# A change to a kernel

A Trainium2 kernel in Tile. Each change is traced through the code before it is run; then its result is given, and at the end why.

## The inputs

From the reference program:

~~~python
D_MODEL = 1024
BATCH = 1
SEQ = 256
DEPTH = 2
CHUNK = 64
Q_BLOCK = 128
ROPE_THETA = 10000.0
EPS = 1e-6
A_HEADS = 4
A_HEAD_DIM = 64
A_WIDTH = A_HEADS * 2 * A_HEAD_DIM
B_HEADS = 8
B_HEAD_DIM = 64
B_WIDTH = B_HEADS * B_HEAD_DIM
IDX_HEADS = 4
IDX_DIM = 64
TOPK_MAX = 256
C_HEADS = 8
C_HEAD_DIM = 64
C_WIDTH = C_HEADS * C_HEAD_DIM
C_LEFT_CHUNKS = 8
REL_CLIP = 256
N_EXPERTS = 16
N_GROUPS = 4
EXPERTS_PER_GROUP = N_EXPERTS // N_GROUPS
TOP_K = 2
D_FF_EXPERT = 512
N_BRANCHES = 3
IN_SIZES = (
    A_WIDTH, A_WIDTH, A_WIDTH,
    B_WIDTH, B_HEAD_DIM, B_HEAD_DIM,
    IDX_HEADS * IDX_DIM, IDX_DIM, IDX_HEADS,
    C_WIDTH, C_WIDTH, C_WIDTH,
    N_BRANCHES * D_MODEL,
)
IN_COLS = sum(IN_SIZES)
kernel_name = "hybrid_gated_diff_dsa_chunkband_grouped_moe"
~~~

The reference program's inputs, by name, type and shape:

~~~text
x: float32 [1, 256, 1024]
c: float32 [1, 1024]
positions: int32 [1, 256]
norm1_g: float32 [2, 1024]
norm2_g: float32 [2, 1024]
w_mod: float32 [2, 1024, 6144]
b_mod: float32 [2, 6144]
w_in: float32 [2, 1024, 7108]
lambda_q1: float32 [2, 64]
lambda_k1: float32 [2, 64]
lambda_q2: float32 [2, 64]
lambda_k2: float32 [2, 64]
a_norm_g: float32 [2, 128]
c_rel_bias: float32 [2, 8, 513]
w_branch_a: float32 [2, 512, 1024]
w_branch_b: float32 [2, 512, 1024]
w_branch_c: float32 [2, 512, 1024]
w_out: float32 [2, 1024, 1024]
router_w: float32 [1024, 16]
router_b: float32 [16]
exp_w1: float32 [2, 16, 1024, 512]
exp_w3: float32 [2, 16, 1024, 512]
exp_w2: float32 [2, 16, 512, 1024]
final_g: float32 [1024]
~~~

## The kernel

This version passes the check below. Parts that the changes do not touch are left out, as marked.

~~~python
import math
from contextlib import ExitStack
import numpy as np
import concourse.bass as bass
import concourse.tile as tile
from concourse import mybir
from concourse.masks import make_identity
F32 = mybir.dt.float32
F32R = mybir.dt.float32r
BF16 = mybir.dt.bfloat16
I32 = mybir.dt.int32
AF = mybir.ActivationFunctionType
ALU = mybir.AluOpType
AX = mybir.AxisListType
PSUM = bass.MemoryType.PSUM
SP = mybir.EngineType.SP
POOL = mybir.EngineType.Pool
L = 2
D = 1024
T = 256
KT = D // 128
NE = 16
FF = 512
EPS = 1e-6
NEG = -1.0e30
PICKED = -3.0e30
LOWEST = -3.0e38
TWO_PI = 2.0 * math.pi
PI_A, PI_B, PI_C = 6.28125, 1.9350051879882812e-3, 3.01991598195675e-7
ROUND = 12582912.0
PI_SAFE = 3.1415925
COLS = {
    "bi": (2048, 452), "bq": (1536, 512), "aq": (0, 512), "ak": (512, 512), "av": (1024, 512),
    "cq": (2500, 512), "ck": (3012, 512), "cv": (3524, 512),
    "gA0": (4036, 512), "gA1": (4548, 512), "gB0": (5060, 512), "gB1": (5572, 512),
    "gC0": (6084, 512), "gC1": (6596, 512),
}
def _pack(parts):
    at, o = {}, 0
    for n, w in parts:
        at[n] = (o, o + w)
        o += w
    return at, o
SM, SM_W = _pack((("c", 8), ("inv", 32), ("lq", 4), ("lk", 4), ("bmod", 96), ("n1", 16), ("n2", 16), ("fg", 8),
                   ("rb", 16), ("ag", 2), ("rw", 128)))
KNOWN = {14: 0, 15: 1}
PLACES = {"M0": [14, 13], "M1": [15, 12], "M2": [0, 11], "M3": [1, 10], "L0": [2, 3], "L1": [4, 5], "L2": [6, 7],
          "L3": [8, 9]}
CAPS = {"M": (96, 32), "L": (64, 64)}
FIRST = [(i, w, h) for w in ("w1", "w3", "w2") for i in KNOWN for h in range(2)]
GROUPS = [["M0"], ["M1", "L0"], ["M2", "L1"], ["M3", "L2"], ["L3"]]
SEQ = ["M0", "M1", "L0", "M2", "L1", "M3", "L2", "L3"]
OH_AT = 1
WARM = 1
SCRIPT = "mmcmcmcmttcmcmcmcccccckckckckckccctpkuuuptpuhps"
REST_AT = 3
ORDER = ["gB0", "gB1", "bi", "bq", "cq", "ck", "cv", "aq", "ak", "gC0", "av", "gC1"]
RAW_BUFS = 6
LATE = ["x0", "x1", "x2"]
HALVES = ["h0", "h1", "h2", "h3"]
HALF_BUFS = 4
NEAR = 8
SPREAD, SPILL = 1, 1
MOD_PLAN = [{5:(0,4),6:(0,5),7:(0,6),9:(0,7),11:(0,8),13:(0,9),14:(0,10),15:(0,11),17:(1,0),18:(1,1),19:(1,2),21:(1,3),22:(1,4)},{1:(1,5),3:(1,6),5:(1,7),7:(1,8),9:(1,9),11:(1,10),13:(1,11)}]
MOD_ROWS = [{}, {}]
EDGE_MODS = []
N_SPLIT = 3
INNER = "FVTS"
IN_STEPS, OUT_STEPS = 4, 5
def expert_steps():
    steps, rest = [], []
    for at, name in enumerate(SEQ):
        for x in range(IN_STEPS):
            steps.append(("in", name, x))
            n = -(-len(rest) // (IN_STEPS - x))
            if x == IN_STEPS - 1 and at < len(SEQ) - 1:
                n = max(0, len(rest) - SPILL)
            steps += rest[:n]
            rest = rest[n:]
        rest += [("out", name, x) for x in range(OUT_STEPS)]
    return steps + rest
def beyond():
    caps = {i: cap for name, ids in PLACES.items() if name[0] in CAPS for i, cap in zip(ids, CAPS[name[0]])}
    return {i: caps[i] for i in sorted(caps) if i in KNOWN or 2 * T // (i + 1) > caps[i]}
def step_units(what, name, x):
    if what == "in":
        return [(i, ("w1", "w3")[x // 2], x % 2) for i in PLACES[name]]
    return [(i, "w2", x - 1) for i in PLACES[name]] if x in (1, 2) else []
def half_order(l):
    n = N_SPLIT if l == 0 else 0
    return ([(c, 0) for c in ORDER[:n]] + [(c, 1) for c in ORDER[:n]] + [(c, h) for c in ORDER[n:] for h in range(2)])
class Unit:
    __slots__ = ("src", "n", "key", "tile", "slot", "halves", "block", "halved", "rows", "rest", "layer", "wide")
    def __init__(self, key, src, n=512, block=None):
        self.key, self.src, self.n, self.block = key, src, n, block
        self.tile, self.slot, self.halves, self.halved = None, None, None, False
        self.rows, self.rest, self.layer, self.wide = False, None, 0, True
class Kernel:
    def __init__(self, ctx, tc, a):
        self.ctx, self.tc, self.a = ctx, tc, a
        self.nc = tc.nc
        self.g = ctx.enter_context(tc.tile_pool(name="g", bufs=1))
        self.ring = ctx.enter_context(tc.tile_pool(name="ring", bufs=1))
        self.ps = ctx.enter_context(tc.tile_pool(name="ps", bufs=1, space=PSUM))
        self.stream, self.issued = [], 0
        self.slots = [f"raw{i}" for i in range(RAW_BUFS)]
        self.parts = list(HALVES)
        self.e = None
# ... lines 109 to 115 left out
        self.sq = None
        self.ahead = 0
        self.l = 0
    def nm(self, s):
        self.n_names += 1
        return f"{s}{self.n_names}"
    def psum(self, tag):
        return self.ps.tile([128, 512], F32, tag=tag, name=self.nm(tag), bufs={"mm": 3, "t": 2, "y": 3}[tag])
    def t(self, pool, shape, dt, tag, bufs=1):
        return pool.tile(shape, dt, tag=tag, name=self.nm(tag), bufs=bufs)
    def add(self, key, src, n=512, block=None, split=True):
        u = Unit(key, src, n, block)
        self.stream.append(u)
        if split:
            self.preps += [(u, 0), (u, 1)]
        return u
# ... lines 132 to 156 left out
    def load(self, u, src, h):
        if u.wide:
            self.nc.sync.dma_start(u.tile[:, 2 * h:2 * h + 2, :u.n], src[:, 2 * h:2 * h + 2])
        else:
            self.nc.sync.dma_start(u.tile[:, :, 256 * h:256 * h + 256], src[:, :, 256 * h:256 * h + 256])
    def free(self, slot):
        self.slots.append(slot)
        self.pump()
    def raw(self, key):
        for u in self.stream:
            if u.key == key:
                assert u.tile is not None, key
                return u
        raise KeyError(key)
    def release(self, u):
        self.slots.append(u.slot)
        self.pump()
# ... lines 174 to 198 left out
    def split_to(self, u, h, ahead=2):
        want = self.preps.index((u, h))
        ahead = min(ahead, len(self.preps) - 1 - want, self.ahead)
        while self.prep_at <= want:
            assert self.prep_one(), u.key
        near = self.stream.index(u) + NEAR
        while self.prep_at <= want + ahead and self.stream.index(self.preps[self.prep_at][0]) <= near:
            if not self.prep_one():
                break
        return u.halves[h]
# ... lines 209 to 221 left out
        self.eps = t(g, [128, 1], F32, "eps")
        nc.vector.memset(self.eps, EPS)
        self.table(AF.Silu)
        self.ident = t(g, [128, 128], F32, "ident")
        make_identity(nc, self.ident)
        self.ones = t(g, [128, 128], F32, "ones")
# ... lines 228 to 234 left out
        self.slot = t(g, [128, 128], F32, "slot")
        nc.gpsimd.iota(self.slot, pattern=[[1, 128]], base=-1024, channel_multiplier=0,
                       allow_small_or_imprecise_dtypes=True)
# ... lines 238 to 246 left out
        self.scale = [[t(g, [128, 8], F32, f"sc{l}{j}") for j in range(2)] for l in range(L)]
    def cact_row(self):
        self.crow = self.t(self.w, [128, 4, T], F32, "yh", 3).rearrange("p a b -> p (a b)")
        self.nc.sync.dma_start(self.crow[0:1], self.a["crow"])
    def fill_row(self):
        nc = self.nc
        accs = [self.psum("t") for _ in range(2)]
        for h in range(2):
            nc.tensor.matmul(accs[h], self.ones[0:1], self.crow[0:1, 512 * h:512 * h + 512], start=True, stop=True)
        for h in range(2):
            nc.scalar.activation(self.crow[:, 512 * h:512 * h + 512], accs[h], AF.Silu)
    def fill_columns(self):
        nc = self.nc
        cs = self.t(self.w, [128, 8], F32, "cs")
        nc.scalar.activation(cs, self.S["c"], AF.Silu)
        self.cact = self.t(self.g, [128, 8, 32], F32, "cact")
        nc.vector.tensor_copy(self.cact, cs.unsqueeze(2).to_broadcast([128, 8, 32]))
    def lambdas(self):
        nc, g, t = self.nc, self.g, self.t
        S = self.S
        lp = t(self.w, [128, 8], F32, "lp")
        le = lp[:, 4:8]
        nc.vector.tensor_mul(lp[:, 0:4], S["lq"], S["lk"])
        acc = self.psum("t")
        nc.tensor.matmul(acc[:, :4], self.ones, lp[:, 0:4], start=True, stop=True)
        nc.vector.tensor_copy(le, acc[:, :4])
        yield
        nc.scalar.activation(le, le, AF.Exp)
        self.nlam = t(g, [128, 2], F32, "nlam")
        self.ag = t(g, [128, 2], F32, "ag")
        for l in range(L):
            lam_init = 0.8 - 0.6 * math.exp(-0.3 * l)
            nc.vector.scalar_tensor_tensor(self.nlam[:, l:l + 1], le[:, 2 * l + 1:2 * l + 2], -lam_init,
                                           le[:, 2 * l:2 * l + 1], op0=ALU.add, op1=ALU.subtract)
            nc.vector.tensor_scalar(self.ag[:, l:l + 1], S["ag"][:, l:l + 1], 1.0 - lam_init, None, op0=ALU.mult)
        yield
    def angles(self):
        nc = self.nc
        room = self.t(self.ring, [128, 5, 64], F32, LATE[0])
        ang, turns, quarter, wrap = [room[:, i].rearrange("p (a b) -> p a b", a=2) for i in range(4)]
        posf = room[:, 4, 0:2]
        nc.vector.tensor_copy(posf, self.posi)
        nc.vector.tensor_mul(ang, posf.unsqueeze(2).to_broadcast([128, 2, 32]),
                             self.S["inv"].unsqueeze(1).to_broadcast([128, 2, 32]))
        nc.vector.tensor_scalar(turns, ang, 1.0 / TWO_PI, ROUND, op0=ALU.mult, op1=ALU.add)
        nc.vector.tensor_scalar(turns, turns, ROUND, None, op0=ALU.subtract)
        for c in (PI_A, PI_B, PI_C):
            nc.vector.scalar_tensor_tensor(ang, turns, -c, ang, op0=ALU.mult, op1=ALU.add)
        nc.vector.tensor_scalar(quarter, ang, math.pi / 2, None, op0=ALU.add)
        nc.vector.tensor_scalar(wrap, quarter, math.pi, -TWO_PI, op0=ALU.is_gt, op1=ALU.mult)
        nc.vector.tensor_add(quarter, quarter, wrap)
        for v in (ang, quarter):
            nc.vector.tensor_scalar(v, v, PI_SAFE, -PI_SAFE, op0=ALU.min, op1=ALU.max)
        return quarter, ang
    def rotary(self, quarter, ang):
        nc = self.nc
        self.cos = self.t(self.g, [128, 2, 64], F32, "cos")
        self.sin = self.t(self.g, [128, 2, 64], F32, "sin")
        nc.scalar.activation(self.cos[:, :, 0:32], quarter, AF.Sin)
        nc.scalar.activation(self.sin[:, :, 32:64], ang, AF.Sin)
        nc.vector.tensor_copy(self.cos[:, :, 32:64], self.cos[:, :, 0:32])
        nc.vector.tensor_scalar(self.sin[:, :, 0:32], self.sin[:, :, 32:64], -1.0, None, op0=ALU.mult)
    def mod_matmul(self, l, c, tag="mm"):
        nc = self.nc
        acc = self.psum(tag)
        for h in range(2):
            u = self.raw(("mod", l, c, h))
            for q in range(4):
                nc.tensor.matmul(acc[32 * q:32 * q + 32], self.cact[:, 4 * h + q, :], u.tile[:, q, :],
                                 start=(h == 0), stop=(h == 1), tile_position=(0, 32 * q), skip_group_check=True)
            self.release(u)
        return acc
    def mod_copy(self, acc):
        sb = self.t(self.w, [128, 512], F32, "modsb", 2)
        self.nc.scalar.copy(sb, acc)
        return sb
    def mod_finish(self, l, c, sb):
        nc = self.nc
        tp = self.psum("t")
        for b in range(4):
            nc.tensor.transpose(tp[:, 128 * b:128 * b + 128], sb[:, 128 * b:128 * b + 128], self.ident)
        j, k0 = divmod(4 * c, 8)
        nc.vector.tensor_reduce(self.mod[l][:, j, k0:k0 + 4],
                                tp.rearrange("p (b q r) -> p b q r", b=4, q=4)[:, :, :, 0], axis=AX.X, op=ALU.add)
        self.mod_bias(l, j, k0, 4)
    def mod_rows(self, l, i, blocks=(0, 1)):
        nc = self.nc
        j, k0 = divmod(2 * i, 8)
        u = self.raw(("modt", l, i))
        v = u.tile.rearrange("p (b a) k -> p b (a k)", b=2)
        for b in blocks:
            nc.vector.scalar_tensor_tensor(v[:, b], v[:, b], 1.0, self.crow, op0=ALU.mult, op1=ALU.mult,
                                           accum_out=self.mod[l][:, j, k0 + b:k0 + b + 1])
        if 1 in blocks:
            self.release(u)
            self.mod_bias(l, j, k0, 2)
    def mod_bias(self, l, j, k0, n):
        nc = self.nc
        out = self.mod[l][:, j, k0:k0 + n]
        o = SM["bmod"][0] + 48 * l + 8 * j + k0
        nc.vector.tensor_add(out, out, self.sm[:, o:o + n])
        if j in (1, 4):
            o = SM["n1" if j == 1 else "n2"][0] + 8 * l + k0
            nc.vector.scalar_tensor_tensor(self.scale[l][j // 4][:, k0:k0 + n], out, 1.0, self.sm[:, o:o + n],
                                           op0=ALU.add, op1=ALU.mult)
    def mod_chunk(self, l, c, tag="mm"):
        self.mod_finish(l, c, self.mod_copy(self.mod_matmul(l, c, tag)))
    def table(self, func):
        self.nc.scalar.activation(self.junk, self.eps, func)
    def sum_squares(self, acc, k, router=False):
        for _ in self.squares(acc, k, router):
            pass
    def squares(self, acc, k, router=False):
        nc = self.nc
        for tt in range(2 if router else 0):
            nc.tensor.matmul(acc[:, 17 * tt:17 * tt + 16], self.xT[:, k, 128 * tt:128 * tt + 128], self.srw[:, k],
                             start=(k == 0 and tt == 0), stop=(k == KT - 1), skip_group_check=True)
        sq = self.t(self.g, [128, T], F32, "uv", 4)
        nc.scalar.activation(sq, self.xT[:, k], AF.Square)
        yield
        for tt in range(2):
            nc.tensor.matmul(acc[:, 17 * tt + 16:17 * tt + 17], sq[:, 128 * tt:128 * tt + 128], self.ones[:, 0:1],
                             start=(k == 0 and tt == 0 and not router), stop=(k == KT - 1), skip_group_check=True)
        yield
    def rstd(self, acc):
        nc = self.nc
        r = self.t(self.g, [128, 2], F32, "rst")
        nc.scalar.activation(r, acc[:, :34].rearrange("p (a e) -> p a e", a=2)[:, :, 16], AF.Sqrt, bias=self.eps,
                             scale=1.0 / D)
        nc.vector.reciprocal(r, r)
        return r
    def spread(self, r, tag):
        nc = self.nc
        std = self.t(self.g, [128, T], F32, "uv", 4)
        for tt in range(2):
            nc.vector.tensor_scalar(std[:, 128 * tt:128 * tt + 128], self.ident, r[:, tt:tt + 1], None, op0=ALU.mult)
        ps = self.psum(tag)
        nc.tensor.matmul(ps[:, :T], self.ones, std, start=True, stop=True)
        return ps[:, :T]
    def router_terms(self, l):
        nc = self.nc
        rw = self.S["rw"].rearrange("p (k e) -> p k e", k=KT)
        self.srw = self.t(self.w, [128, KT, 16], F32, "srw")
        nc.vector.tensor_tensor(self.srw, rw, self.scale[l][1].unsqueeze(2).to_broadcast([128, KT, 16]), op=ALU.mult)
        self.srs = srs = self.t(self.g, [128, T], F32, "uv", 4)[:, :128]
        nc.vector.tensor_tensor(srs.rearrange("p (k e) -> p k e", k=KT), rw, self.mod[l][:, 3].unsqueeze(2).to_broadcast([128, KT, 16]), op=ALU.mult)
    def router_shift(self):
        nc = self.nc
        tp = self.psum("t")
        nc.tensor.matmul(tp[:, :128], self.ones, self.srs, start=True, stop=True)
        self.cst = self.t(self.g, [128, 16], F32, "cst")
        nc.vector.tensor_reduce(self.cst, tp[:, :128].rearrange("p (k e) -> p e k", k=KT), axis=AX.X, op=ALU.add)
    def modulate(self, rstd, scale, shift):
        nc = self.nc
        self.uh = self.t(self.g, [128, KT, T], F32R, "uh")
        self.ul = self.t(self.g, [128, KT, T], F32R, "ul")
        vs = {}
        def high(k):
            v = vs[k] = self.t(self.g, [128, T], F32, "uv", 4)
            nc.vector.scalar_tensor_tensor(v, self.xT[:, k], scale[:, k:k + 1], rstd, op0=ALU.mult, op1=ALU.mult)
            nc.scalar.activation(self.uh[:, k], v, AF.Identity, bias=shift[:, k:k + 1])
        def low(k):
            nc.vector.scalar_tensor_tensor(self.ul[:, k], vs[k], shift[:, k:k + 1], self.uh[:, k].bitcast(F32),
                                           op0=ALU.add, op1=ALU.subtract)
        for k0 in range(0, KT, 2):
            for f in (high, low):
                for k in (k0, k0 + 1):
                    f(k)
            yield
    def modulate_whole(self, rstd, scale, shift):
        nc = self.nc
        self.u = self.t(self.g, [128, KT, T], F32, "uh")
        for k in range(KT):
            v = self.t(self.g, [128, T], F32, "uv", 4)
            nc.vector.scalar_tensor_tensor(v, self.xT[:, k], scale[:, k:k + 1], rstd, op0=ALU.mult, op1=ALU.mult)
            nc.scalar.activation(self.u[:, k], v, AF.Identity, bias=shift[:, k:k + 1])
            yield 1
    def u_parts(self):
        return [[x[:, k] for k in range(KT)] for x in (self.uh, self.ul)]
    def by_token(self, key, outs, fine=False):
        nc = self.nc
        for h in range(2):
            u = self.raw((*key, h))
            for q in range(2):
                hi, lo = self.split_to(u, q)
# ... lines 432 to 442 left out
            yield
    def by_channel(self, key, outs, mh, ml, done=None, tick=lambda: None, fine=False):
        nc = self.nc
        def part(b, q, h, hi, lo):
            o = outs[b // 2][:, T * (b % 2):T * (b % 2) + T]
            cs = slice(128 * b, 128 * b + 128)
            for k in range(2):
                kk = 4 * h + 2 * q + k
                nc.tensor.matmul(o, hi[:, k, cs], mh[kk], start=(kk == 0 and b % 2 == 0), stop=False,
                                 skip_group_check=True)
                nc.tensor.matmul(o, hi[:, k, cs], ml[kk], start=False, stop=False, skip_group_check=True)
                nc.tensor.matmul(o, lo[:, k, cs], mh[kk], start=False, stop=(kk == 7), skip_group_check=True)
        for h in range(2):
# ... lines 456 to 470 left out
            yield
    def rope(self, ps, tt, n):
        nc = self.nc
        nh = n // 64
# ... lines 475 to 484 left out
        return r, s
    def to_channels(self, r, dst, tt, scale=1.0):
        nc = self.nc
        tp = self.psum("t")
        for b in range(4):
            nc.tensor.transpose(tp[:, 128 * b:128 * b + 128], r[:, 128 * b:128 * b + 128], self.ident)
        nc.scalar.mul(dst[:, :, 128 * tt:128 * tt + 128], tp.rearrange("p (b q) -> p b q", b=4), scale)
    def post_rope(self, outs):
        rs = []
        for tt in range(2):
            r, s = self.rope(outs[tt], tt, 512)
            self.nc.vector.tensor_add(r, r, s)
            rs.append(r)
        return rs
# ... lines 499 to 503 left out
        for tt in range(2):
# ... lines 505 to 513 left out
    def scores(self, qt, q, blocks, k, kblock):
        nc = self.nc
        nk = 256 if qt else 128
        s = [self.psum("y") for _ in range(2)]
        for j, b in enumerate(blocks):
            for r in range(2):
                rows = slice(64 * r, 64 * r + 64)
                nc.tensor.matmul(s[r][:, nk * j:nk * j + nk], q[rows, b, 128 * qt:128 * qt + 128],
                                 k[rows, kblock(b), 0:nk], start=True, stop=True)
        return s
    def hide(self, v, qt):
        nk = 256 if qt else 128
        self.nc.vector.memset(v[0:64, :, nk - 64:nk], NEG)
# ... lines 527 to 543 left out
    def top(self, qt, rounds):
        nc = self.nc
        nk = 256 if qt else 128
        sc = self.sc[qt][:, :nk]
        for _ in range(rounds):
            m8 = self.t(self.w, [128, 8], F32, "m8", 2)
            nc.vector.max(m8, sc)
            nc.vector.match_replace(sc, m8, sc, PICKED)
    def top_mask(self, qt):
        nk = 256 if qt else 128
        sc = self.sc[qt][:, :nk]
        self.nc.vector.tensor_scalar(sc, sc, 0.5 * (NEG + PICKED), NEG, op0=ALU.is_gt, op1=ALU.mult)
    def softmax(self, br, qt, blocks, s):
# ... lines 557 to 561 left out
        sums = self.t(self.w, [128, 2, 4], F32, "sums", 2)
# ... lines 563 to 579 left out
        return p, sums
    def normalise(self, br, qt, blocks, p, sums):
        nc = self.nc
        nk = 256 if qt else 128
# ... lines 584 to 602 left out
    def turn(self, br, p):
        nc = self.nc
        pT = self.vp[:, 1]
        for r in range(1 if br == "A" else 2):
            tp = self.psum("t")
            for i in range(4):
                nc.tensor.transpose(tp[:, 128 * i:128 * i + 128], p[:, r, 128 * i:128 * i + 128], self.ident)
            nc.scalar.copy(pT[:, r], tp)
        return pT
# ... lines 612 to 642 left out
    def finish_a(self):
        nc = self.nc
        rs = self.t(self.w, [128, 2, 4], F32, "rsA")
        nc.scalar.activation(rs, self.ssA, AF.Sqrt, bias=self.eps, scale=1.0 / 128.0)
        nc.vector.reciprocal(rs, rs)
        for qt in range(2):
            for b in range(4):
                v = self.oA[qt][:, 128 * b:128 * b + 128]
                nc.vector.tensor_scalar(v, v, rs[:, qt, b:b + 1], None, op0=ALU.mult)
    def turn_a(self):
        nc = self.nc
        yh, yl = self.y["A"]
        g = self.ag[:, self.l:self.l + 1]
        for qt in range(2):
# ... lines 657 to 662 left out
            nc.vector.scalar_tensor_tensor(yl[:, :, qs], tv, g, yh[:, :, qs].bitcast(F32), op0=ALU.mult,
                                           op1=ALU.subtract)
    def branch(self, br, c, first, last):
        nc = self.nc
        u = self.raw(("br", self.l, br, c))
        yh, yl = self.y[br]
# ... lines 669 to 688 left out
    def mixers(self, l, parts, angles):
# ... lines 690 to 694 left out
        after = {}
        def at(step, fn):
            after.setdefault(step, []).append(fn)
        last = {c: i for i, (c, h) in enumerate(half_order(l)) if h == 1}
        held = {}
# ... lines 700 to 726 left out
        def flip(c):
            if c == "bi":
                self.kk = t(self.ring, [128, 2, 4, T], F32, LATE[1])
                dst = self.qkB = self.kk[:, 0]
            else:
                dst = t(w, [128, 4, T], F32, "q", 2) if c[1] == "q" else self.kk[:, 1]
                setattr(self, c[1] + c[0].upper(), dst)
            for tt in range(2):
                self.to_channels(held["r_" + c][tt], dst, tt, 0.125 if c[1] == "q" else 1.0)
        def new_y(br):
            self.y[br] = (t(w, [128, 4, T], F32R, "yh", 3), t(w, [128, 4, T], F32R, "yl", 3))
# ... lines 738 to 748 left out
        def job(br, qt, blocks, s0):
            jobs[s0] = br, qt, blocks
        def scores(br, qt, blocks):
            q = {"A": lambda: self.qA, "B": lambda: self.qB, "C": lambda: self.qC}[br]()
            k = {"A": lambda: self.kA, "B": lambda: self.qkB, "C": lambda: self.kC}[br]()
            s = self.scores(qt, q, blocks, k, (lambda b: 0) if br == "B" else (lambda b: b))
            return self.softmax(br, qt, blocks, s)
        def act(what, step):
            if what == "F":
                for fn in after.get(step, ()):
                    fn()
            elif what == "V" and step - 3 in jobs:
                self.values(*jobs[step - 3], state.pop(step - 3))
            elif what == "T" and step - 2 in jobs:
                state[step - 2] = self.turn(jobs[step - 2][0], state[step - 2])
            elif what == "S" and step in jobs:
                state[step] = self.normalise(*jobs[step], *scores(*jobs[step]))
        def load_bias():
            self.bias = t(self.ring, [128, 8, T], F32, LATE[0])
            nc.sync.dma_start(self.bias, a["bias"][l])
# ... lines 769 to 788 left out
        for step, slot in zip((18, 21, 24), LATE):
# ... lines 790 to 792 left out
        def open_chunk(c, tag="mm", **more):
            held[c] = [self.psum(tag if isinstance(tag, str) else next(tag)) for _ in range(2)]
            key = ("in", l, c)
            gens[c] = (self.by_token(key, held[c], **more) if c in ("bi", "bq", "aq", "ak", "av", "cv") else
                       self.by_channel(key, held[c], *self.u_parts(), **more))
        def step_done(step, c, h):
            if h == 1:
                post(c)
            for what in INNER:
                act(what, step)
            for li in MOD_ROWS[l].get(step, ()):
                self.mod_rows(*li)
            if step - 1 in mods:
                self.mod_finish(*mods[step - 1], held.pop("mod"))
            if step in mods:
                held["mod"] = self.mod_copy(self.mod_matmul(*mods[step]))
# ... lines 809 to 836 left out
        for step, (c, h) in order:
            if h == 0:
                open_chunk(c)
            next(gens[c])
            step_done(step, c, h)
        act("F", 24)
        self.router_terms(l)
        self.acc = "B"
        self.branch("B", 0, True, False)
        self.finish_a()
# ... lines 847 to 851 left out
        for c in ("gA0", "gA1"):
# ... lines 853 to 855 left out
            if c == "gA0":
                self.sg["A"] = t(w, [128, KT, T], F32, "sg", 2)
            for d in range(2):
                k = 4 * int(c[2]) + 2 * d
# ... lines 860 to 863 left out
            else:
                self.table(AF.Sqrt)
            self.branch("A", int(c[2]), False, True)
        rt = self.psum("y")
        for oc in range(2):
            outs = [self.psum("mm") for _ in range(2)]
            def residual(b):
                k = 4 * oc + b
                nc.vector.scalar_tensor_tensor(self.xT[:, k], outs[b // 2][:, T * (b % 2):T * (b % 2) + T],
                                               self.mod[l][:, 2, k:k + 1], self.xT[:, k], op0=ALU.mult, op1=ALU.add)
            def done(b):
                residual(b)
                if b:
                    self.sum_squares(rt, 3 + b, True)
            ms = [[x[k // 4][:, k % 4] for k in range(KT)] for x in (self.mh, self.ml)]
            small = (x for k in range(4) for x in self.squares(rt, k, True))
            for _ in self.by_channel(("out", l, oc), outs, *ms, *((done, lambda: next(small, None)) if oc else ())):
                pass
            if oc == 0:
                for b in range(4):
                    residual(b)
        self.sum_squares(rt, KT - 1, True)
        return rt
    def route(self, l, rt):
        nc, e, S = self.nc, self.e, self.S
        t = self.t
        rv = rt[:, :34].rearrange("p (a e) -> p a e", a=2)
        rst = self.rstd(rt)
        std = self.spread(rst, "y")
        lg = t(e, [128, 2, 16], F32, "lg")
        for tt in range(2):
            nc.vector.scalar_tensor_tensor(lg[:, tt], rv[:, tt, 0:16], rst[:, tt:tt + 1], self.cst, op0=ALU.mult,
                                           op1=ALU.add)
        aff = t(e, [128, 2, 16], F32, "aff")
        nc.scalar.activation(aff, lg, AF.Sigmoid)
        sel = t(e, [128, 2, 16], F32, "rsel")
        self.rank_comb = t(e, [128, 2, 32], F32, "rankcomb")
        self.comb = self.rank_comb[:, :, 16:32]
        self.order = t(e, [128, 16], F32, "order")
        self.who = t(e, [128, 16], I32, "whoi")
        self.over = t(e, [128, 2], F32, "over")
        self.cnt = None
        self.regs = {}
        self.whole = []
        acts = {"m": self.modulate_whole(std, self.scale[l][1], self.mod[l][:, 3]), "c": self.choose(l, aff, sel),
                "k": self.combine(aff, sel), "p": self.places(), "t": self.to_tokens(), "u": self.token_rest()}
        for c in SCRIPT:
            if c == "h":
                self.one_hot(GROUPS[0])
            elif c == "s":
                self.table(AF.Silu)
            else:
                next(acts[c], None)
        for c in "mckptu":
            assert next(acts[c], None) is None, c
    def choose(self, l, aff, sel):
        nc, e, S = self.nc, self.e, self.S
# ... lines 921 to 949 left out
        for tt in range(2):
# ... lines 951 to 953 left out
        for tt in range(2):
# ... lines 955 to 959 left out
        for tt in range(2):
# ... lines 961 to 1013 left out
        at = t(e, [128, 32], F32, "at")
# ... lines 1015 to 1017 left out
        for tt in range(2):
# ... lines 1019 to 1023 left out
        for tt in range(2):
# ... lines 1025 to 1040 left out
    def reg(self, i):
        if i not in self.regs:
            self.regs[i] = self.nc.values_load(self.who[0:1, i:i + 1], engines=(SP,), min_val=0, max_val=NE - 1)
        return self.regs[i]
# ... lines 1045 to 1058 left out
    def token_rest(self):
        for tp, tt, cs in self.whole:
            self.nc.vector.tensor_sub(self.tl[:, tt, cs], tp, self.th[:, tt, cs].bitcast(F32))
            yield 1
# ... lines 1063 to 1101 left out
        for tt in range(2):
            nc.tensor.transpose(tp[:, 128 * tt:128 * tt + 128], oh[:, tt, o:o + 128].bitcast(F32), self.ident)
        for tt in range(2):
            nc.tensor.matmul(tp[:, T:T + 32], oh[:, tt, o:o + 128], self.comb2[:, tt], start=(tt == 0), stop=(tt == 1),
                             skip_group_check=True)
        st = self.t(self.e, [128, T], F32R, "st", 3)
# ... lines 1108 to 1114 left out
    def silu(self, p1, w, tag="sil", bufs=3):
        sil = self.t(self.e, [128, FF], F32, tag, bufs)
        self.nc.scalar.activation(sil[0:w], p1[0:w], AF.Silu)
        return sil
    def gated(self, sil, p3, weight):
        self.nc.vector.scalar_tensor_tensor(sil, sil, weight, p3, op0=ALU.mult, op1=ALU.mult)
        return sil
    def residual(self, l, k, ps):
        nc = self.nc
        for b in range(2):
            nc.vector.scalar_tensor_tensor(self.xT[:, k + b], ps[:, T * b:T * b + T], self.mod[l][:, 5, k + b:k + b + 1],
                                           self.xT[:, k + b], op0=ALU.mult, op1=ALU.add)
    def turn_g(self, g, w, dst, off):
        nc = self.nc
        tp = self.psum("t")
        for b in range(4):
            nc.tensor.transpose(tp[:, w * b:w * b + w], g[0:w, 128 * b:128 * b + 128], self.ident[0:w, 0:w])
        nc.scalar.copy(dst[:, :, off:off + w], tp[:, :4 * w].rearrange("p (b s) -> p b s", b=4))
    def dense_down(self, l, c, w, g, done=lambda: None):
        for d in range(2):
            o = self.psum("y")
            for e in range(2):
                cs = slice(128 * (2 * d + e), 128 * (2 * d + e) + 128)
                for b in range(4):
                    self.nc.tensor.matmul(o[:, T * e:T * e + T], w[:, b, cs], g[:, b], start=(b == 0), stop=(b == 3))
            if d == 1:
                done()
            self.residual(l, 4 * c + 2 * d, o)
            yield
    def rows_of(self, name):
        caps = CAPS[name[0]]
        return [(i, sum(caps[:x]), caps[x]) for x, i in enumerate(PLACES[name])]
    def side_by_side(self, name, o, lhs, rhs, start, stop):
        rows = self.rows_of(name)
        step = math.gcd(*(w for _, _, w in rows))
        for (_, r, w), x in zip(rows, rhs):
            for c in range(r, r + w, step):
                self.nc.tensor.matmul(o[c:c + step], lhs[:, c:c + step], x, start=start, stop=stop, skip_group_check=True)
    def light_in(self, l, name):
        nc = self.nc
        rows = self.rows_of(name)
        gb, _, s0 = self.where[name]
        st, cw = self.back(name)
        sil = None
        for wn in ("w1", "w3"):
            o = self.psum("mm")
            for h in range(2):
                us = [self.raw(("ex", l, i, wn, h)) for i, _, _ in rows]
                for k in range(4):
                    kk = 4 * h + k
                    self.side_by_side(name, o, gb[:, kk, s0:], [u.tile[:, k] for u in us], kk == 0, kk == 7)
                for u in us:
                    self.release(u)
                if h == 1:
                    if wn == "w1":
                        sil = self.silu(o, 128)
                    else:
                        self.g_out[name] = (self.gated(sil, o, cw), st)
                yield
    def light_out(self, l, name):
        g, st = self.g_out.pop(name)
        gt = self.t(self.e, [128, 4, 128], F32, "gt", 2)
        self.turn_g(g, 128, gt, 0)
        yield
        last = name == SEQ[-1]
        done = []
        for c in range(2):
            us = [self.raw(("ex", l, i, "w2", c)) for i in PLACES[name]]
            yh, yl = [self.t(self.e, [128, 512], F32R, x, 2) for x in ("yeh", "yel")]
            for o, n in ((0, 256), (256, 256)) if last and c else ((0, 512),):
                cs = slice(o, o + n)
                ps = self.psum("y")
                for b in range(4):
                    self.side_by_side(name, ps[:, :n], gt[:, b], [u.tile[:, b, cs] for u in us], b == 0, b == 3)
                self.nc.scalar.copy(yh[:, cs], ps[:, :n])
                self.nc.vector.tensor_sub(yl[:, cs], ps[:, :n], yh[:, cs].bitcast(F32))
                if last and done:
                    self.scatter(l, *done[-1])
                done.append((4 * c + o // 128, n // 128, st, yh[:, cs], yl[:, cs]))
            for u in us:
                self.release(u)
            yield
        if not last:
            for d in done:
                self.scatter(l, *d)
                yield
            return
        self.acc = self.psum("t")
        sums = [self.squares(self.acc, k) for k in range(KT)]
        for k in range(2):
            next(sums[k])
        self.scatter(l, *done[-1])
        for k in range(KT):
            if k > 1:
                next(sums[k])
            next(sums[k], None)
        yield
    def scatter(self, l, k0, n, st, yh, yl):
        nc = self.nc
        for d in range(0, n, 2):
            o = self.psum("y")
            for e in range(2):
                cs = slice(128 * (d + e), 128 * (d + e) + 128)
                nc.tensor.matmul(o[:, T * e:T * e + T], yh[:, cs], st, start=True, stop=False)
                nc.tensor.matmul(o[:, T * e:T * e + T], yl[:, cs], st, start=False, stop=True)
            self.residual(l, k0 + d, o)
    def rest(self, l):
        nc, a, e = self.nc, self.a, self.e
        n = nc.values_load(self.more[0:1], min_val=0, max_val=32 * T + 32)
        with self.tc.If(n > 0):
            wt = self.t(e, [128, 4, 512], F32, "gb", 2)
            g = self.t(e, [128, KT, T], F32, "gb", 2)[:, :4]
            cw = self.t(e, [128, 2, 16], F32, "cwr")
            for i, cap in beyond().items():
                nc.vector.scalar_tensor_tensor(cw[:, :, i:i + 1], self.rank2[:, :, i:i + 1], cap - 1024.0,
                                               self.combp[:, :, i:i + 1], op0=ALU.is_ge, op1=ALU.mult)
            sils = [self.t(e, [128, FF], F32, "sil", 3) for _ in range(2)]
            for i in beyond():
                r = KNOWN[i] if i in KNOWN else nc.values_load(self.who[0:1, i:i + 1], engines=(POOL,), min_val=0,
# ... lines 1234 to 1249 left out
                for c in range(2):
                    nc.gpsimd.dma_start(wt, self.expert_block(l, r, "w2", c))
                    for _ in self.dense_down(l, c, wt, g):
                        pass
    def expert_block(self, l, r, wn, h):
        if wn == "w2":
            v = self.a["exp_w2"][l][bass.ds(r, 1), :, 512 * h:512 * h + 512]
        else:
            v = self.a["exp_" + wn][l][bass.ds(r, 1), 512 * h:512 * h + 512, :]
        return v.rearrange("o (k p) n -> p (o k) n", p=128)
    def experts(self, l):
        gens = {}
        for what, name, x in expert_steps():
            group = next(i for i, g in enumerate(GROUPS) if name in g)
            if x == 0:
                if what == "in" and name == GROUPS[group][0]:
                    if group == REST_AT:
                        self.rest(l)
# ... lines 1268 to 1274 left out
    def plan(self):
        a = self.a
        def block(w, r0, c0, n=512):
            return lambda: w[r0:r0 + 512, c0:c0 + n].rearrange("(k p) n -> p k n", p=128)
        def mod(l, c):
            for h in range(2):
                self.add(("mod", l, c, h), block(a["w_mod"][l], 512 * h, 512 * c), split=False)
        def rows(l, i):
            u = self.add(("modt", l, i), lambda: a["w_modt"][l, 2 * i:2 * i + 2].rearrange("b p (a k) -> p b a k", a=2),
                         split=False)
            u.rows = True
            return u
        def fill(l, s):
            if s in MOD_PLAN[l]:
                mod(*MOD_PLAN[l][s])
            for li in MOD_ROWS[l].get(s, ()):
                rows(*li)
        def proj(l, c):
            c0, n = COLS[c]
            for h in range(2):
                self.add(("in", l, c, h), block(a["w_in"][l], 512 * h, c0, n), n)
        for l in range(L):
            order = list(enumerate(half_order(l)))
            first = len(self.stream)
            if l == 0:
                for s in range(4):
                    rows(0, s).halved = 2
                    rows(0, 4 + s).halved = 2
                    for i, c in enumerate(ORDER[:N_SPLIT]):
# ... lines 1304 to 1309 left out
                        else:
                            u = Unit(("rest", *key), None)
                            u.rest = next(x for x in self.stream if x.key == key)
                            self.stream.append(u)
                            u = u.rest
                        self.preps.append((u, s % 2))
                        if s == 3:
                            fill(0, N_SPLIT + i)
# ... lines 1318 to 1334 left out
            def expert(i, wn, h, l=l):
                self.add(("ex", l, i, wn, h), lambda: self.expert_block(l, KNOWN[i] if i in KNOWN else self.reg(i), wn, h),
                         block=None if i in KNOWN else l, split=False)
            for u in FIRST:
                expert(*u)
            for what, name, x in expert_steps():
                for u in step_units(what, name, x):
                    if u not in FIRST:
                        expert(*u)
            for u in self.stream[-2:]:
                u.halved, u.wide = 1, False
                r = Unit(("rest", *u.key), None)
                r.rest = u
                self.stream.append(r)
            for u in self.stream[first:]:
                u.layer = l
    def warm(self, n):
        for _ in range(n):
            self.prep_one()
    def build(self):
        nc, tc = self.nc, self.tc
        self.plan()
        rstd = None
        for l in range(L):
            with tc.tile_pool(name=f"w{l}", bufs=1) as self.w:
                if l == 0:
                    self.prologue()
                    self.fill_columns()
                    self.fill_row()
                    angles = self.angles()
                    self.lam = self.lambdas()
                    next(self.lam)
                    acc = self.psum("y")
                    for k in range(4):
                        self.sum_squares(acc, k)
                    self.mod_rows(0, 0)
                    for k in range(4, KT):
                        self.sum_squares(acc, k)
                    self.table(AF.Sqrt)
                    self.mod_rows(0, 4, (0,))
                    rstd = self.spread(self.rstd(acc), "t")
                    self.mod_rows(0, 4, (1,))
                elif MOD_ROWS[l]:
                    self.cact_row()
                rt = self.mixers(l, self.modulate(rstd, self.scale[l][0], self.mod[l][:, 0]), angles)
            with tc.tile_pool(name=f"e{l}", bufs=1) as self.e:
                self.slots += self.parts + ["ul"]
                self.parts = []
                self.pump()
                self.where = {}
                self.route(l, rt)
                self.experts(l)
                self.parts = [x for x in self.slots if x[0] == "h"] + self.parts
                self.slots = [x for x in self.slots if x[0] == "r"]
            self.e = None
            r = self.rstd(self.acc)
            rstd = self.spread(r, "y")
            if l == 0:
                self.warm(WARM)
        out = self.a["out"].rearrange("(k p) t -> p k t", p=128)
        for k in range(KT):
            nc.vector.scalar_tensor_tensor(self.xT[:, k], self.xT[:, k], self.S["fg"][:, k:k + 1], rstd, op0=ALU.mult,
                                           op1=ALU.mult)
            if k % 2:
                nc.sync.dma_start(out[:, k - 1:k + 1], self.xT[:, k - 1:k + 1])
def kernel(**inputs):
    import concourse.bacc as bacc
    from concourse.bass_utils import run_bass_kernel_spmd
    f = {k: np.asarray(v) for k, v in inputs.items()}
    def cols(v):
        return v.reshape(-1, 128).T
    def half(a, b):
        v = np.zeros((128, 4), a.dtype)
        v[:64] = np.stack([a, b], 1).reshape(4, 64).T
        return v
    inv = (10000.0 ** (-np.arange(32) / 32)).astype(np.float32)
    rw = f["router_w"].reshape(KT, 128, NE).transpose(1, 0, 2)
    parts = {
        "c": cols(f["c"][0]), "bmod": cols(f["b_mod"].reshape(-1)), "n1": cols(f["norm1_g"].reshape(-1)),
# ... lines 1414 to 1419 left out
    arrays = {
# ... lines 1421 to 1424 left out
        "x": f["x"][0].T,
        "bias": f["c_rel_bias"][:, :, rel].transpose(0, 2, 1, 3),
    }
    for n in ("w_mod", "w_in", "w_branch_a", "w_branch_b", "w_branch_c", "w_out", "exp_w1", "exp_w3", "exp_w2"):
# ... lines 1429 to 1431 left out
    aps = {k[3:-5]: nc.dram_tensor(k, v.shape, mybir.dt.from_np(v.dtype), kind="ExternalInput").ap()
           for k, v in arrays.items()}
    aps["out"] = nc.dram_tensor("out_0_dram", (D, T), F32, kind="ExternalOutput").ap()
    with tile.TileContext(nc) as tc, ExitStack() as ctx:
        k = Kernel(ctx, tc, aps)
        ctx.enter_context(tc.manual_schedule())
# ... lines 1438 to 1441 left out
~~~

## The check

Each version is built for the chip and then run in the instruction-level simulator with its race detector on. The run must end, and the outputs must be finite and agree with the reference within bounds. A version can fail by a data race, a semaphore race, a deadlock, NaN or inf, wrong values, a read of memory that it has not written, or a refusal by the build. The simulator fills memory that was never written with NaN and refuses most reads of bytes that still belong to an earlier tile. Tile gives a tile its slot at its first write; tiles of one tag take their slots in the order in which the code first writes them, while other ready work may be reordered; a deadlock over slots is found when the kernel is built.

## Change 1, to the kernel above

~~~diff
--- before.py
+++ after.py
@@ -52,6 +52,7 @@
 SEQ = ["M0", "M1", "L0", "M2", "L1", "M3", "L2", "L3"]
 OH_AT = 1
 WARM = 1
+FIN = 2
 SCRIPT = "mmcmcmcmttcmcmcmcccccckckckckckccctpkuuuptpuhps"
 REST_AT = 3
 ORDER = ["gB0", "gB1", "bi", "bq", "cq", "ck", "cv", "aq", "ak", "gC0", "av", "gC1"]
@@ -364,9 +365,11 @@
         sq = self.t(self.g, [128, T], F32, "uv", 4)
         nc.scalar.activation(sq, self.xT[:, k], AF.Square)
         yield
-        for tt in range(2):
+        for tt in range(2 if router else 0):
             nc.tensor.matmul(acc[:, 17 * tt + 16:17 * tt + 17], sq[:, 128 * tt:128 * tt + 128], self.ones[:, 0:1],
-                             start=(k == 0 and tt == 0 and not router), stop=(k == KT - 1), skip_group_check=True)
+                             start=False, stop=(k == KT - 1), skip_group_check=True)
+        nc.tensor.matmul(acc[:, T:], self.ones, sq, start=(k == 0 and not router), stop=(k == KT - 1),
+                         skip_group_check=True)
         yield
     def rstd(self, acc):
         nc = self.nc
@@ -375,14 +378,11 @@
                              scale=1.0 / D)
         nc.vector.reciprocal(r, r)
         return r
-    def spread(self, r, tag):
-        nc = self.nc
-        std = self.t(self.g, [128, T], F32, "uv", 4)
-        for tt in range(2):
-            nc.vector.tensor_scalar(std[:, 128 * tt:128 * tt + 128], self.ident, r[:, tt:tt + 1], None, op0=ALU.mult)
-        ps = self.psum(tag)
-        nc.tensor.matmul(ps[:, :T], self.ones, std, start=True, stop=True)
-        return ps[:, :T]
+    def spread(self, acc):
+        std = acc[:, T:]
+        self.nc.scalar.activation(std, acc[:, T:], AF.Sqrt, bias=self.eps, scale=1.0 / D)
+        self.nc.vector.reciprocal(std, std)
+        return std
     def router_terms(self, l):
         nc = self.nc
         rw = self.S["rw"].rearrange("p (k e) -> p k e", k=KT)
@@ -889,7 +889,7 @@
         t = self.t
         rv = rt[:, :34].rearrange("p (a e) -> p a e", a=2)
         rst = self.rstd(rt)
-        std = self.spread(rst, "y")
+        std = self.spread(rt)
         lg = t(e, [128, 2, 16], F32, "lg")
         for tt in range(2):
             nc.vector.scalar_tensor_tensor(lg[:, tt], rv[:, tt, 0:16], rst[:, tt:tt + 1], self.cst, op0=ALU.mult,
@@ -1176,39 +1176,50 @@
         gt = self.t(self.e, [128, 4, 128], F32, "gt", 2)
         self.turn_g(g, 128, gt, 0)
         yield
-        last = name == SEQ[-1]
+        if name == SEQ[-1]:
+            yield from self.final_out(l, name, gt, st)
+            return
         done = []
         for c in range(2):
             us = [self.raw(("ex", l, i, "w2", c)) for i in PLACES[name]]
-            yh, yl = [self.t(self.e, [128, 512], F32R, x, 2) for x in ("yeh", "yel")]
-            for o, n in ((0, 256), (256, 256)) if last and c else ((0, 512),):
-                cs = slice(o, o + n)
-                ps = self.psum("y")
-                for b in range(4):
-                    self.side_by_side(name, ps[:, :n], gt[:, b], [u.tile[:, b, cs] for u in us], b == 0, b == 3)
-                self.nc.scalar.copy(yh[:, cs], ps[:, :n])
-                self.nc.vector.tensor_sub(yl[:, cs], ps[:, :n], yh[:, cs].bitcast(F32))
-                if last and done:
-                    self.scatter(l, *done[-1])
-                done.append((4 * c + o // 128, n // 128, st, yh[:, cs], yl[:, cs]))
+            done.append((4 * c, 4, st, *self.down(name, gt, us, 0, 512)))
             for u in us:
                 self.release(u)
             yield
-        if not last:
-            for d in done:
-                self.scatter(l, *d)
-                yield
-            return
+        for d in done:
+            self.scatter(l, *d)
+            yield
+    def final_out(self, l, name, gt, st):
         self.acc = self.psum("t")
         sums = [self.squares(self.acc, k) for k in range(KT)]
-        for k in range(2):
+        us = [[self.raw(("ex", l, i, "w2", c)) for i in PLACES[name]] for c in range(2)]
+        a = self.down(name, gt, us[0], 0, 512)
+        for u in us[0]:
+            self.release(u)
+        b = self.down(name, gt, us[1], 0, 256)
+        self.scatter(l, 0, 4, st, *a)
+        yield
+        c = self.down(name, gt, us[1], 256, 256, lambda: [next(x) for x in sums[:4]])
+        for u in us[1]:
+            self.release(u)
+        self.scatter(l, 4, 2, st, *b)
+        for k in range(FIN):
             next(sums[k])
-        self.scatter(l, *done[-1])
-        for k in range(KT):
-            if k > 1:
+        self.scatter(l, 6, 2, st, *c)
+        for k in range(FIN, KT):
+            if k > 3:
                 next(sums[k])
-            next(sums[k], None)
+            next(sums[k])
         yield
+    def down(self, name, gt, us, o, n, meanwhile=lambda: None):
+        yh, yl = [self.t(self.e, [128, 512], F32R, x, 2)[:, :n] for x in ("yeh", "yel")]
+        ps = self.psum("y")[:, :n]
+        for b in range(4):
+            self.side_by_side(name, ps, gt[:, b], [u.tile[:, b, o:o + n] for u in us], b == 0, b == 3)
+        meanwhile()
+        self.nc.scalar.copy(yh, ps)
+        self.nc.vector.tensor_sub(yl, ps, yh.bitcast(F32))
+        return yh, yl
     def scatter(self, l, k0, n, st, yh, yl):
         nc = self.nc
         for d in range(0, n, 2):
@@ -1372,7 +1383,7 @@
                         self.sum_squares(acc, k)
                     self.table(AF.Sqrt)
                     self.mod_rows(0, 4, (0,))
-                    rstd = self.spread(self.rstd(acc), "t")
+                    rstd = self.spread(acc)
                     self.mod_rows(0, 4, (1,))
                 elif MOD_ROWS[l]:
                     self.cact_row()
@@ -1387,8 +1398,7 @@
                 self.parts = [x for x in self.slots if x[0] == "h"] + self.parts
                 self.slots = [x for x in self.slots if x[0] == "r"]
             self.e = None
-            r = self.rstd(self.acc)
-            rstd = self.spread(r, "y")
+            rstd = self.spread(self.acc)
             if l == 0:
                 self.warm(WARM)
         out = self.a["out"].rearrange("(k p) t -> p k t", p=128)
~~~

### Trace

1. The diff, hunk by hunk.
 - `FIN = 2` is a new constant.
 - `squares`: the per-token column at `17 * tt + 16` is now written only for the router. A new matmul `self.ones` × `sq` fills `acc[:, T:]`, columns 256..511 of the same bank.
 - `spread(acc)`: no longer takes a `uv` tile or a PSUM tile of its own. It applies Sqrt and reciprocal in place on `acc[:, T:]` and returns that slice.
 - `route`: `spread(rt)` on the `y` tile `rt`.
 - `light_out`, `final_out`, `down`: the tail of the last expert pair is reordered. Tags `yeh`/`yel` (2 slots), `y` (3), `t` (2), `uv` (4).
 - `build`: layer 0's `rstd` moves from a new `t` tile into the `y` tile `acc`. The end-of-layer `rstd` moves from a new `y` tile into the `t` tile `self.acc`.

2. Accumulation flags in `squares`. Without the router, k=0 gives `start=True` on columns 256..511, and k=1..7 add. Columns 0..255 are neither written nor read. With the router, the first matmul at k=0, tt=0 has `start=(k == 0 and tt == 0)`. The Trainium skill's page on PSUM says that this clears the written-bits of the whole 2 KiB bank over the written quadrants, here all four. The following matmuls at 17..32, 16, 33 and 256..511 have `start=False`, find clear bits and overwrite; k=1..7 add. Columns 0..33 and 256..511 are disjoint. `ones` as the 128×128 stationary operand puts the sum over channels on every partition. The values agree.

3. Operands of the new `spread`. ScalarE reads fp32 PSUM and writes fp32 PSUM; VectorE's reciprocal has one PSUM input and an fp32 PSUM output. In `modulate`, `in0` is `self.xT[:, k]` in SBUF and `in1=rstd` is in PSUM, so there is one PSUM tensor input. All are legal. `self.rstd(rt)` still reads columns 16 and 33, written in router mode; the other two callers of `rstd` are gone, so the unwritten columns are not read.

4. `final_out`, by hand. Are both `raw` calls safe before `us[0]` is released? By `expert_steps`, `rest` is emptied at the last `in` step, so all earlier units are released by then and four w2 units remain. The expert phase has 6 + 4 + 1 = 11 slots in `self.slots`. `pump` is left out, but slot count gives no reason for `assert u.tile is not None` to fire.
 `yeh`: a takes slot 0, b slot 1. c needs a's slot, and `self.scatter(l, 0, 4, st, *a)` has already emitted a's last reads. The `y` tiles go a, b, two in the scatter, c, one, one; each is read out before the third following one.

5. Squares in the tail. `meanwhile` advances `sums[0..3]` once, after scatter a has updated `xT[0..3]`: four `uv` slots are filled. `for k in range(FIN)` emits the matmuls for k=0,1, with k=0 first as its `start` needs. Scatter c updates `xT[6..7]`. Then k=2,3 get their matmul, and k=4..7 get Square and matmul. k=4 reuses the `uv` slot of k=0, whose matmul is already emitted. Each generator has two yields, so no bare `next` runs out. `light_out` now has three yields for L3 instead of four, against `OUT_STEPS` = 5; the old form already ran out before the fifth call. The tail holds.

6. `route`. `rt` stays in one `y` slot through `modulate_whole`; before, `rt` and the spread's own `y` tile overlapped. Pressure on `y` is no greater.

7. Layer 0's `rstd`. `acc = self.psum("y")` now lives until the last read of `rstd` in `modulate`, at k=7. Before, `self.spread(self.rstd(acc), "t")` let the `y` slot go after `rstd`. Who wants `y` meanwhile?
 `half_order(0)` with `N_SPLIT = 3` begins (gB0,0), (gB1,0), (bi,0), (gB0,1), … `open_chunk` takes two PSUM tiles per chunk, so six accumulators stay open together. `mm` has 3 slots, so at least three must come from elsewhere; `next(tag)` in `open_chunk` exists for that. The banks are 3 `mm`, 2 `t` and 3 `y`.

8. When are the six first written, relative to k=7 of `modulate`? `plan` for l=0 loops `for s in range(4)`: `rows(0, s)`, `rows(0, 4 + s)`, then a quarter `(u, s % 2)` for each of the three chunks. In `mod_rows`, i=0 and i=4 give shift and scale for channel blocks 0,1; i=1 and i=5 for blocks 2,3, and so on to 6,7. `build` runs only `mod_rows(0, 0)` and `mod_rows(0, 4, …)` before `mixers`. So the design alternates: modulate two blocks, one quarter of all three chunks, next rows. All six accumulators are first written in quarter 0, while `modulate` still has k=2..7 to go and `rstd` to read.

9. Which tags hold the six? The lines that make the iterator are left out. Three `mm` plus three `y` fills both tags. The old code put layer 0's `rstd` in `t` and layer 1's, where `n = 0` and no six are open, in `y`; that choice fits `y` being full in layer 0. A mix with one `t` would leave room now, and the printed lines do not exclude it.

10. Follow three `mm` and three `y`. One `y` slot is `acc`, so the sixth accumulator's first matmul in quarter 0 waits for k=7 of `modulate`. Does VectorE reach k=7 alone? The split weights have `HALF_BUFS = 4`, and each quarter uses three. Prep 7, first of quarter 2, needs the half of prep 3 (bi, quarter 0), which the blocked matmul is to read. By the plan's order prep 7 comes before the rows for blocks 6,7 and the last modulate pair. TensorE waits for `rstd`'s release, the release waits for k=7, and k=7 waits behind a half that TensorE holds: a cycle.

11. Layer 1. `self.acc` holds one `t` through `modulate`. The other `t` slot serves transposes one at a time, each read out before the next is needed, and six accumulators are not open. No cycle shows here.

12. Weighing. Arithmetic, flags, tail order and operand rules hold. The one serious change is the unmoved `acc = self.psum("y")`, which now carries `rstd` across the six-accumulator phase of layer 0. If that phase takes all three `y` slots, as the old choice of `t` suggests, the slot wait closes a cycle that the build finds first. The remaining doubt is the left-out tag iterator. The forecast is a deadlock.

Verdict before the run: it deadlocks (chance of passing: 25 in 100).

### Result

The version deadlocked.

~~~text
DeadlockException: Deadlock detected!
Tile y57_264 (needed by I-274, InstMatmult from kernel.py::438) is waiting for a slot of tag 'y' of pool 'ps' (bufs=3); all of that tag's slots are held by y34_150, y54_235, y56_263.
Tile h275_405 (needed by I-406, InstTensorCopy from kernel.py::193) is waiting for a slot of tag 'h2' of pool 'ring' (bufs=1); all of that tag's slots are held by h258_265.
Tile raw478_476 (needed by I-477, InstDMACopy from kernel.py::156) is waiting for a slot of tag 'raw4' of pool 'ring' (bufs=1); all of that tag's slots are held by raw468_361.
If the tiles on a line above must be live at the same time, raise bufs= for their tag or give some of them another tag.
  line 1445, in kernel: with tile.TileContext(nc) as tc, ExitStack() as ctx:
~~~

## Trying a fix

Step 10 found it: `y34_150` is likely `acc`, kept by `rstd`; with `y54_235` and `y56_263` it fills `y` against `y57_264`, while `h275_405` awaits `h258_265`. The changed `spread(acc)` call did it. The repair must keep `rstd` in `t`, as before.

~~~diff
--- before.py
+++ after.py
@@ -1376,5 +1376,5 @@
                     self.lam = self.lambdas()
                     next(self.lam)
-                    acc = self.psum("y")
+                    acc = self.psum("t")
                     for k in range(4):
                         self.sum_squares(acc, k)
~~~

All three `y` slots are free for the six accumulators again, and `modulate` holds one `t`, as it did in the kernel that passed. New is only that this `t` is taken from the first square on; the tiles of `fill_row` and `lambdas` are read out by work emitted earlier. What the deadlock may have hidden is layer 1, where `self.acc` now holds a `t`, and the reordered tail. Neither shows a cycle, so a pass is likely. Chance of passing: 88 in 100.

The patched version passed the check.

The pass confirms that moving `acc` to tag `t` removes the deadlock and that no second fault lay behind it for the check; the patched version was not run on a chip. The message does not say which line made `y34_150`; that a patch to the tag of `acc` alone removes the deadlock bears out that it is `acc`. That the six accumulators need all three `y` slots rests on the left-out tag iterator together with the message. The patch cures the fault and gives up no part of the change. Only `t` has one slot less during layer 0's squares. "The repair must keep `rstd` in `t`" is too strong: copying `rstd` out of PSUM would also free the `y` slot.

## Why change 1 failed

The deciding rule comes from Tile's allocation and from the message: a slot stays held until its tile's last access. `std = acc[:, T:]` makes every `high(k)` in `modulate`, up to k=7, an access of the accumulator. Before the change, `self.spread(self.rstd(acc), "t")` moved the result to a `t` tile, so the `y` slot was free once `self.rstd(acc)` had read it.

On a chip. The build stops while the instructions are being ordered, so no program exists and nothing reaches a chip.

The trace in hindsight. Steps 7 to 10 decided it. Step 9 inferred the split of three `mm` and three `y` because the tag iterator is left out; the message, with a fourth `y` tile waiting, settles that `y` runs out. Step 10's exact chain through prep 7 rested on left-out prep and pump code; the `h2` wait agrees with it, and the message adds a raw-slot wait that the step did not name.

Step 11 found no cycle in layer 1, and steps 4 and 5 found none in the tail; the patched version's pass agrees. Step 4's count of 11 slots is not settled by the printed lines, since the loop over `LATE` in `mixers`, whose body is left out, may add three more; more slots would not weaken its conclusion.

To carry over. When a result is left in place in a PSUM accumulator instead of copied to another tag, count the tiles of the accumulator's tag that must be live together with it before the result's last read, and compare with `bufs`. More tiles than slots means that a first write waits; it is a deadlock when the release that this write waits for depends, in turn, on this write or on work that has to wait behind it.
